# A change to a kernel

A Trainium2 kernel in Tile for eight cores. Each change is traced through the code before it is run; then its result is given, and at the end why.

## The inputs

From the reference program:

~~~python
D_MODEL = 1024
BATCH = 1
SEQ = 1024
DEPTH = 1
D_MIX = D_MODEL
HEAD_DIM = 64
D_ATTN = D_MIX // 2
D_CONV = D_MIX - D_ATTN
N_HEADS = D_ATTN // HEAD_DIM
N_KV_HEADS = 2
GQA_GROUP = N_HEADS // N_KV_HEADS
D_KV = N_KV_HEADS * HEAD_DIM
WINDOW = 128
BLOCK = WINDOW
CONV_WIDTH = 31
N_BUCKETS = 32
MAX_DISTANCE = 128
D_FF = 2816
FFN_CONV_WIDTH = 3
LN_EPS = 1e-5
DEEPNORM_ALPHA = (2.0 * DEPTH) ** 0.25
DEEPNORM_BETA = (8.0 * DEPTH) ** -0.25
Q_END = D_ATTN
K_END = Q_END + D_KV
V_END = K_END + D_KV
A_END = V_END + D_CONV
D_IN = A_END + D_CONV
kernel_name = "hybrid_swa_sink_conformer_convffn_deepnorm"
_first_inputs = setup_float32
_narrow_inputs = setup_float32
~~~

The reference program's inputs, by name, type and shape, before any split over the cores:

~~~text
x: bfloat16 [1, 1024, 1024]
w_in: bfloat16 [1, 1024, 1792]
b_in: bfloat16 [1, 1792]
attn_sinks: bfloat16 [1, 8]
rel_bias_table: bfloat16 [32, 8]
conv_dw_w: bfloat16 [1, 31, 512]
conv_dw_b: bfloat16 [1, 512]
conv_ln_g: bfloat16 [1, 512]
conv_ln_b: bfloat16 [1, 512]
attn_out_gain: bfloat16 [1, 512]
conv_out_gain: bfloat16 [1, 512]
w_out: bfloat16 [1, 1024, 1024]
b_out: bfloat16 [1, 1024]
ln1_g: bfloat16 [1, 1024]
ln1_b: bfloat16 [1, 1024]
w_up: bfloat16 [1, 1024, 5632]
ffn_dw_w: bfloat16 [1, 3, 5632]
ffn_dw_b: bfloat16 [1, 5632]
w_down: bfloat16 [1, 2816, 1024]
ln2_g: bfloat16 [1, 1024]
ln2_b: bfloat16 [1, 1024]
~~~

## The kernel

This version passes the check below. Parts that the changes do not touch are left out, as marked.

~~~python
import math
import ml_dtypes
import numpy as np
import concourse.bass as bass
import concourse.tile as tile
from concourse import mybir
from concourse.kernels.custom_comms.operand import DstId, remote_transfer
from concourse.libnrt import (
    TRN2_NUM_CORES_PER_NODE,
    PhysicalAddress,
    get_dma_mask_from_physical,
    logical_to_physical_core_id,
)
BF = mybir.dt.bfloat16
F32 = mybir.dt.float32
ACT = mybir.ActivationFunctionType
ALU = mybir.AluOpType
AX = mybir.AxisListType.X
ALPHA = 2.0 ** 0.25
EPS = 1e-5
NEG = -1e30
NODE = TRN2_NUM_CORES_PER_NODE
def input_shard_spec():
    return {}
def _bucket(n):
    nf = np.maximum(n, 16).astype(np.float32)
    large = 16 + (np.log(nf / np.float32(16)) / np.float32(math.log(8.0)) * np.float32(16)).astype(np.int32)
    return np.where(n < 16, n, np.minimum(large, 31))
def _constants():
    bf = ml_dtypes.bfloat16
    eye = np.eye(128, dtype=np.float32)
    mats = np.concatenate([eye, eye[:, ::-1], np.tile(eye[0:32, 0:32], (4, 1))], axis=1).astype(bf)
    onehot = np.zeros((32, 128), np.float32)
    for e in range(128, 256):
        onehot[_bucket(np.array(255 - e)), e - 128] = 1.0
    flags = np.zeros((8, 8), np.float32)
    for r in range(8):
        flags[r, 0] = NEG if r == 0 else 0.0
        flags[r, 1] = 0.0 if r == 0 else 1.0
        flags[r, 2] = 1.0 - r % 2
        flags[r, 3] = r % 2
    return mats, onehot.astype(bf), flags
def _peer(arm, rank):
    node_logical = arm.logical - arm.logical % 8 + rank
    phys = logical_to_physical_core_id(node_logical % NODE, arm.node_id_4, trn_type="TRN2")
    me = arm.pa.phys % NODE
    return PhysicalAddress.from_phys(arm.pa.phys - me + phys), get_dma_mask_from_physical(me, phys)
def _take(mask, n, skip=0):
    bits = [e for e in range(16) if mask >> e & 1]
    skip = skip if skip >= 0 else len(bits) + skip
    assert len(bits) >= skip + n
    return sum(1 << e for e in bits[skip:skip + n])
def _bc(ap, dims):
    return bass.AP(tensor=ap.tensor, offset=ap.offset, ap=[list(ap.ap[0])] + [list(d) for d in dims])
def kernel(tc, ins, outs):
    from contextlib import ExitStack
    nc = tc.nc
    out = outs[0]
    out2 = out[0] if len(out.shape) == 3 else out
    x = ins["x"][0]
    w_in = ins["w_in"][0]
    w_out = ins["w_out"][0]
    w_up = ins["w_up"][0]
    w_down = ins["w_down"][0]
    b_in = ins["b_in"]
    vec = nc.vector
    act = nc.scalar
    pool = nc.gpsimd
    pe = nc.tensor
    sp = nc.sync
    ET = mybir.EngineType
    mats_np, onehot_np, flags_np = _constants()
    mats_d = nc.inline_tensor(mats_np, name="k_mats")
    onehot_d = nc.inline_tensor(onehot_np, name="k_onehot")
    flags_d = nc.inline_tensor(flags_np, name="k_flags")
    scratch = nc.dram_tensor("bias_scratch", [8, 384], BF)
    es = ExitStack()
    with es, nc.allow_non_contiguous_dma(reason="small parameter rows"):
        sb = es.enter_context(tc.sbuf_pool(name="sb", bufs=1))
        es.enter_context(tc.manual_schedule(engines={ET.PE, ET.DVE, ET.Activation, ET.Pool, ET.SP}))
        def T(shape, dt, name, **kw):
            return sb.tile(shape, dt, name=name, tag=name, **kw)
        eb_cm = tc.sbuf_pool(name="eb", bufs=1)
        eb = eb_cm.__enter__()
        w1_cm = tc.sbuf_pool(name="w1", bufs=1, side="right")
        w1 = w1_cm.__enter__()
        ps = es.enter_context(tc.psum_pool(name="ps", bufs=8))
        def E(shape, dt, name, **kw):
            return eb.tile(shape, dt, name=name, tag=name, **kw)
        def PS(shape, dt, name):
            return ps.tile(shape, dt, name=name, tag="A", bufs=8)
        L = T([128, 8, 128], BF, "L")
# ... lines 93 to 99 stand in the diff
        antid = mats[:, 128:256]
        id32 = mats[:, 256:288]
        wa = w1.tile([128, 8, 512], BF, name="wa", tag="wa")
        wg = w1.tile([128, 8, 512], BF, name="wg", tag="wg")
        wqkv = w1.tile([128, 8, 768], BF, name="wqkv", tag="wqkv")
        prow1 = E([128, 128], BF, "prow1")
        prowb = E([14, 128], BF, "prowb")
        prow2 = E([32, 128], BF, "prow2")
        prow3 = E([128, 128], BF, "prow3")
        onehot = E([32, 128], BF, "onehot")
        table = E([32, 8], BF, "table")
        flags = T([128, 8], F32, "flags")
        sink_b = T([128, 8], BF, "sink_b")
        bv = E([128, 128], BF, "bv")
        sp.dma_start(out=wa[:, :, 0:256], in_=wi[:, :, 768:1024])
        pid_sp = sp.partition_id()
        c_sp = pid_sp % 2
        sp.dma_start(out=xin[:, 1, :], in_=x[bass.ds(pid_sp * 128, 128), :])
        sp.dma_start(out=xin[:, 0, :], in_=x[bass.ds((pid_sp + 7) % 8 * 128, 128), :])
        sp.dma_start(out=wg[:, :, 0:256], in_=wi[:, :, 1280:1536])
        act.dma_start(out=mats[:], in_=mats_d[:, :])
# ... lines 121 to 127 stand in the diff
        pool.dma_start(out=prow2[0:4, :], in_=ins["conv_ln_g"][0].rearrange("(r c) -> r c", c=128))
        pool.dma_start(out=prow2[4:8, :], in_=ins["conv_ln_b"][0].rearrange("(r c) -> r c", c=128))
        pool.dma_start(out=prow2[8:12, :].rearrange("j (v d) -> j v d", v=2),
                       in_=ins["attn_out_gain"][0].rearrange("(v j d) -> j v d", v=2, j=4))
        pool.dma_start(out=prow2[12:16, :], in_=ins["conv_out_gain"][0].rearrange("(r c) -> r c", c=128))
        pool.dma_start(out=prow2[16:24, :], in_=ins["ln1_g"][0].rearrange("(r c) -> r c", c=128))
        pool.dma_start(out=prow2[24:32, :], in_=ins["ln1_b"][0].rearrange("(r c) -> r c", c=128))
        pool.dma_start(out=sink_b[:], in_=ins["attn_sinks"][0:1, :].to_broadcast([128, 8]))
        pool.dma_start(out=bv[:], in_=b_in[0:1, 640:768].to_broadcast([128, 128]))
        zz = T([128, 128], BF, "zz")
        vec.memset(zz[:], 0.0)
        ones = T([128, 128], BF, "ones")
        vec.memset(ones[:], 1.0)
        o512 = T([128, 1], BF, "o512")
        vec.memset(o512[:], 1.0 / 512)
        mhalf = T([128, 1], F32, "mhalf")
        vec.memset(mhalf[:], -0.5)
        vrow = E([8, 384], BF, "vrow")
        vec.memset(vrow[:], NEG)
        def warm(n):
            d_ = PS([128, 128], F32, "warm")
            for _ in range(n):
                pe.matmul(d_[:], lhsT=zz[:], rhs=zz[:], start=True, stop=True)
        warm(34)
        tabp = E([32, 8], BF, "tabp")
        vec.tensor_copy(tabp[:].rearrange("q (v p h) -> q v p h", v=2, p=2), table[:].rearrange("q (v h p) -> q v p h", v=2, p=2))
        vps = PS([8, 128], F32, "vps")
        pe.matmul(vps[:], lhsT=tabp[:], rhs=onehot[:], start=True, stop=True)
        vec.tensor_copy(vrow[:, 128:256], vps[:])
        sp.dma_start(out=scratch[:, :], in_=vrow[:])
        sp.dma_start(out=wa[:, :, 256:512], in_=wi[:, :, 1024:1280])
# ... lines 159 to 175 stand in the diff
            return sp.dma_start(out=wup[:, v_, :, c0:c1], in_=wuv[:, :, bass.ds(c_sp * 1408 + 2816 * v_ + c0, c1 - c0)])
# ... lines 177 to 193 stand in the diff
            for v_ in range(2):
                pool.dma_start(out=prow3[22 * s + 11 * v_:22 * s + 11 * v_ + 11, :],
                               in_=src.rearrange("(r c) -> r c", c=128)[bass.ds(pid_pl % 2 * 11 + 22 * v_, 11), :])
        xT = E([128, 8, 256], BF, "xT")
        for blk in (1, 0):
            for hf in range(2):
                tp = PS([128, 4, 128], BF, "tp")
                for k in range(4):
                    pe.transpose(tp[:, k, :], xin[:, blk, 512 * hf + 128 * k:512 * hf + 128 * k + 128], ident)
                o = xT[:, 4 * hf:4 * hf + 4, 128 * blk:128 * blk + 128]
                if hf:
                    vec.tensor_copy(o, tp[:])
                else:
                    act.copy(o, tp[:])
        pc = T([128, 46], F32, "pc")
        vec.tensor_copy(pc[:, 0:14], ptb[:])
        hpc = T([128, 24], F32, "hpc")
        vec.tensor_scalar(out=hpc[:, 0:14], in0=pc[:, 0:14], scalar1=0.5, scalar2=None, op0=ALU.mult)
# ... lines 212 to 263 stand in the diff
        pt2 = PS([128, 32], BF, "pt2")
# ... lines 265 to 270 stand in the diff
            pe.matmul(kp[:], lhsT=wqkv[:, k, 512:640], rhs=xT[:, k, :], start=k == 0, stop=k == 7)
        kT = T([128, 256], BF, "kT")
        vec.tensor_scalar(out=kT[:], in0=kp[:], scalar1=pc[:, 4:5], scalar2=None, op0=ALU.add)
# ... lines 274 to 308 stand in the diff
        rden = T([128, 8], F32, "rden")
        P = E([128, 8, 256], BF, "P")
        PT = E([128, 2, 2, 512], BF, "PT")
        def smax(g_):
            gs = slice(2 * g_, 2 * g_ + 2)
            vec.tensor_reduce(out=nm[:, gs], in_=S[g_][:], axis=AX, op=ALU.max, negate=True)
            vec.tensor_tensor(out=nm[:, gs], in0=nm[:, gs], in1=nsink[:, gs], op=ALU.min)
            for j in range(2):
                hd = 2 * g_ + j
                act.activation(P[:, hd, :], S[g_][:, j, :], ACT.Exp, bias=nm[:, hd:hd + 1], accum_out=den[:, hd:hd + 1])
        def snk(kv):
            hs = slice(4 * kv, 4 * kv + 4)
            vec.tensor_tensor(out=es_[:, hs], in0=nm[:, hs], in1=sink[:, hs], op=ALU.add)
            act.activation(es_[:, hs], es_[:, hs], ACT.Exp)
        def normalise(kv, n_act):
            hs = slice(4 * kv, 4 * kv + 4)
            vec.tensor_tensor(out=den[:, hs], in0=den[:, hs], in1=es_[:, hs], op=ALU.add)
            vec.reciprocal(rden[:, hs], den[:, hs])
            for j in range(4):
                hd = 4 * kv + j
                if j < 4 - n_act:
                    vec.tensor_scalar(out=P[:, hd, :], in0=P[:, hd, :], scalar1=rden[:, hd:hd + 1], scalar2=None, op0=ALU.mult)
                else:
                    act.activation(P[:, hd, :], P[:, hd, :], ACT.Copy, scale=rden[:, hd:hd + 1])
        def pt_t(kv):
            r = []
            for kt in range(2):
                pt = PS([128, 4, 128], BF, "pt")
                r.append(pt)
                for j in range(4):
                    pe.transpose(pt[:, j, :], P[:, 4 * kv + j, 128 * kt:128 * kt + 128], ident)
            return r
# ... lines 341 to 370 stand in the diff
            cs = slice(256 * hf, 256 * hf + 256)
            vec.tensor_scalar(out=cn[:, cs], in0=cv[:, cs], scalar1=mv[:, 0:1], scalar2=rs[:], op0=ALU.subtract, op1=ALU.mult)
            ct = PS([128, 2, 128], BF, "ct")
            cts.append(ct)
            for j in range(2):
                pe.transpose(ct[:, j, :], cn[:, 256 * hf + 128 * j:256 * hf + 128 * j + 128], ident)
# ... lines 377 to 392 stand in the diff
        G = w2.tile([128, 8, 1024], BF, name="G", tag="G")
        shared = [L[:], LH[:], R[:], G[:]]
        cc = es.enter_context(tc.collective(replica_groups=[list(range(8))], shared_outs=shared, sems=7))
        sems = cc.sems
# ... lines 397 to 450 stand in the diff
        xts = []
        for u in range(2):
            us = slice(512 * u, 512 * u + 512)
            vec.tensor_scalar(out=xn[:, us], in0=r_[:, us], scalar1=mv1[:, 0:1], scalar2=rs1[:], op0=ALU.subtract, op1=ALU.mult)
            xt = PS([128, 4, 128], BF, "xt")
            xts.append(xt)
            for k in range(4):
                pe.transpose(xt[:, k, :], xn[:, 512 * u + 128 * k:512 * u + 128 * k + 128], ident)
        for k in range(8):
            if k < 4:
                act.activation(x1T[:, k, :], xts[0][:, k, :], ACT.Identity, bias=pc[:, 38 + k:39 + k], scale=pc[:, 30 + k:31 + k])
            else:
                vec.tensor_scalar(out=x1T[:, k, :], in0=xts[1][:, k - 4, :], scalar1=pc[:, 30 + k:31 + k], scalar2=pc[:, 38 + k:39 + k],
                                  op0=ALU.mult, op1=ALU.add)
        x1h = T([128, 8, 2], BF, "x1h")
        halo_copy = vec.tensor_copy(x1h[:], x1T[:, :, 126:128])
        pt3 = PS([128, 88], BF, "pt3")
        pe.transpose(pt3[:], prow3[0:88, :], ident[0:88, 0:88])
        fc = T([128, 88], F32, "fc")
        fcv = fc[:].rearrange("p (s v j) -> p s v j", s=4, v=2)
        ptv = pt3[:].rearrange("p (s v j) -> p s v j", s=4, v=2)
        vec.tensor_copy(fcv[:, :, 0, :], ptv[:, :, 0, :])
        vec.tensor_scalar(out=fcv[:, :, 1, :], in0=ptv[:, :, 1, :], scalar1=1.0 / ALPHA, scalar2=None, op0=ALU.mult)
        junk = T([128, 1], F32, "junk")
        act.activation(junk[:], o512[:], ACT.Silu)
        eb_cm.__exit__(None, None, None)
        lb = es.enter_context(tc.sbuf_pool(name="lb", bufs=1, reuse_waits="tile"))
        wdn = lb.tile([128, 11, 1024], BF, name="wdn", tag="wdn")
        d0 = load_up(512, 1024, 1)
        tc.add_manual_dep(d0.ins, halo_copy.ins.name, mybir.DependencyInfo(mybir.DependencyClass.Sync, mybir.DependencyReason.DATA),
                          reason="weights after the exchange")
        sp.dma_start(out=wdn[:, 0:6, :], in_=w_down[bass.ds(c_sp * 1408, 768), :].rearrange("(k p) n -> p k n", p=128))
        load_up(1024, 1408, 0)
        load_up(1024, 1408, 1)
        sp.dma_start(out=wdn[:, 6:11, :], in_=w_down[bass.ds(c_sp * 1408 + 768, 640), :].rearrange("(k p) n -> p k n", p=128))
        rows_ = []
        for nm_, key in (("g2", "ln2_g"), ("b2", "ln2_b")):
            t_ = lb.tile([128, 1024], BF, name=nm_, tag=nm_)
            sp.dma_start(out=t_[:], in_=ins[key][0:1, :].to_broadcast([128, 1024]))
            rows_.append(t_)
        g2, b2 = rows_
        def xfer(arm, rank, sem, src, dst, n, skip=0, mask=None):
            pa, ok = _peer(arm, rank)
            return remote_transfer(dst_ids=[DstId(rid=pa.rid, pnc=pa.pnc)], dma_engine_mask=_take(ok if mask is None else mask, n, skip),
                                   remote_sem=sem.sem, src=src, dst=dst)
        NX = 12
        for arm in tc.SwitchCoreId([ET.Pool], n=4 * NODE):
            r = arm.logical % 8
            cc.remote_dma_fused([xfer(arm, r ^ 1, sems[0], x1T[:], L[:], NX)])
            if r % 2:
                src = x1h[:].rearrange("p k t -> p (k t)") if r < 7 else zz[:, 0:16]
                cc.remote_dma_fused([xfer(arm, (r + 1 + d) % 8, sems[1], src, LH[:], 2, 2 * d - 4) for d in range(2)])
        X = lb.tile([128, 8, 260], BF, name="X", tag="X")
        vec.tensor_copy(X[:, :, 132:260], x1T[:])
        cc.wait_inc(sems[1], 2, acquire=[LH[:]])
        cc.wait_inc(sems[0], NX, acquire=[L[:]])
        NE = 5
        order = [(j, v_) for j in range(11) for v_ in range(2)]
        U = {}
        for i in range(NE):
            j, v_ = order[i]
            U[i] = PS([128, 260], F32, "up")
            for k in range(8):
                pe.matmul(U[i][:, 132:260], lhsT=wup[:, v_, k, 128 * j:128 * j + 128], rhs=x1T[:, k, :], start=k == 0, stop=k == 7)
        hm = lb.tile([128, 2, 8, 2], F32, name="hm", tag="hm")
        LHv = LH[:].rearrange("p (k t) -> p k t", k=8)
        vec.tensor_scalar(out=hm[:, 0], in0=x1h[:], scalar1=flags[:, 2:3], scalar2=None, op0=ALU.mult)
        vec.tensor_copy(X[:, :, 2:130], L[:])
        vec.tensor_scalar(out=hm[:, 1], in0=L[:, :, 126:128], scalar1=flags[:, 3:4], scalar2=None, op0=ALU.mult)
        vec.scalar_tensor_tensor(out=X[:, :, 0:2], in0=LHv, scalar=flags[:, 3:4], in1=hm[:, 0], op0=ALU.mult, op1=ALU.add)
        vec.scalar_tensor_tensor(out=X[:, :, 130:132], in0=LHv, scalar=flags[:, 2:3], in1=hm[:, 1], op0=ALU.mult, op1=ALU.add)
        hT = lb.tile([128, 11, 256], BF, name="hT", tag="hT")
        def up(i):
            j, v_ = order[i]
            if i < NE:
                p_ = U[i]
                for k in range(8):
                    pe.matmul(p_[:, 0:132], lhsT=wup[:, v_, k, 128 * j:128 * j + 128], rhs=X[:, k, 0:132], start=k == 0, stop=k == 7)
            else:
                p_ = PS([128, 260], F32, "up")
                for k in range(8):
                    pe.matmul(p_[:], lhsT=wup[:, v_, k, 128 * j:128 * j + 128], rhs=X[:, k, :], start=k == 0, stop=k == 7)
            return p_[:].rearrange("p (b t) -> p b t", b=2)
        def w(s, v_, j):
            c = 22 * s + 11 * v_ + j
            return fc[:, c:c + 1]
        def gate_a(pd):
            j, a_ = pd
            sg = lb.tile([128, 256], F32, name="sg", tag="sg", bufs=2)
            act.activation(sg[:], a_[0][:].rearrange("p b t -> p (b t)"), ACT.Silu)
            pd.append(sg)
        def gate_v(pd):
            j, a_, sg = pd
            vec.tensor_tensor(out=hT[:, j, :], in0=sg[:], in1=a_[1][:].rearrange("p b t -> p (b t)"), op=ALU.mult)
        def act_pair(j, pg, pu, pend):
            a_ = [lb.tile([128, 2, 128], F32, name="acc", tag="acc", bufs=6) for _ in range(2)]
            pv = (pg, pu)
            def first(v_):
                act.activation(a_[v_][:], pv[v_][:, :, 2:130], ACT.Identity, bias=w(3, v_, j), scale=w(2, v_, j))
            def tap(s, v_):
                vec.scalar_tensor_tensor(out=a_[v_][:], in0=pv[v_][:, :, s:s + 128], scalar=w(s, v_, j), in1=a_[v_][:], op0=ALU.mult, op1=ALU.add)
# ... lines 552 to 562 left out
        def down(d_, blk, j, c0, n):
            pe.matmul(d_[:, 0:n], lhsT=hT[:, j, 128 * blk:128 * blk + 128], rhs=wdn[:, j, c0:c0 + n], start=j == 0, stop=j == 10 and blk == 0)
        dp = [PS([128, 512], F32, "dp") for _ in range(2)]
        do = [PS([128, 512], F32, "do")]
# ... lines 567 to 585 left out
        do += [PS([128, 256], F32, "do") for _ in range(2)]
        part = lb.tile([128, 1024], BF, name="part", tag="part")
        act.copy(part[:, 0:512], dp[0][:])
# ... lines 589 to 594 left out
        def add_x(q):
            c0, n = cols[q]
            for k in range(c0 // 128, (c0 + n) // 128):
                pe.matmul(do[q][:, 128 * k - c0:128 * k - c0 + 128], lhsT=x1T[:, k, :], rhs=ident, start=False, stop=False)
        def add_r(q):
            c0, n = cols[q]
            pe.matmul(do[q][:, 0:n], lhsT=ident, rhs=R[:, c0:c0 + n], start=False, stop=True)
# ... lines 602 to 614 left out
        for q in range(4):
            vec.bn_stats(s2[:, q, :], yq[q])
        m2 = lb.tile([128, 2], F32, name="m2", tag="m2")
        vec.bn_aggr(m2[:], s2[:])
# ... lines 619 to 621 left out
        qs = [slice(256 * q, 256 * q + 256) for q in range(4)]
        rs2 = rstd_of("rs_2", m2[:, 1:2], eps=EPS / ALPHA ** 2)
        def centre(q):
            vec.scalar_tensor_tensor(out=t2[:, qs[q]], in0=yq[q], scalar=m2[:, 0:1], in1=g2[:, qs[q]], op0=ALU.subtract, op1=ALU.mult)
        def scale_(q):
            vec.scalar_tensor_tensor(out=o2[:, qs[q]], in0=t2[:, qs[q]], scalar=rs2[:], in1=b2[:, qs[q]], op0=ALU.mult, op1=ALU.add)
# ... lines 628 to 634 left out
        for arm in tc.SwitchCoreId([ET.Pool], n=4 * NODE):
            r = arm.logical % 8
            for q in range(4):
                us = slice(256 * q, 256 * q + 256)
                cc.remote_dma_fused([xfer(arm, 0, sems[3 + q], o2[:, us], G[:, r, us], 16 if r < 4 else 8)])
        for arm in tc.SwitchCoreId([ET.Pool, ET.SP], n=4 * NODE):
            if arm.logical % 8 == 0:
                for q in range(4):
                    us = slice(256 * q, 256 * q + 256)
                    cc.wait_inc(sems[3 + q], 96, acquire=[G[:, :, us]])
                    sp.dma_start(out=ov[:, :, us], in_=G[:, :, us])
~~~

## The check

Each version is built for the chip and then run in the instruction-level simulator with its race detector on. The run must end, and the outputs must be finite and agree with the reference within bounds. A version can fail by a data race, a semaphore race, a deadlock, NaN or inf, wrong values, a read of memory that it has not written, or a refusal by the build. The simulator fills memory that was never written with NaN and refuses most reads of bytes that still belong to an earlier tile. Tile gives a tile its slot at its first write; tiles of one tag take their slots in the order in which the code first writes them, while other ready work may be reordered; a deadlock over slots is found when the kernel is built.

## Change 1, to the kernel above

~~~diff
--- before.py
+++ after.py
@@ -93,7 +93,7 @@
         LH = T([128, 16], BF, "LH")
         R = T([128, 1024], BF, "R")
         wi = w_in.rearrange("(k p) n -> p k n", p=128)
-        diag = E([128, 32, 4, 32], BF, "diag")
+        diag = E([128, 4, 32, 32], BF, "diag")
         xin = E([128, 2, 1024], BF, "xin")
         mats = T([128, 288], BF, "mats")
         ident = mats[:, 0:128]
@@ -121,7 +121,9 @@
         act.dma_start(out=table[:], in_=ins["rel_bias_table"][:, :])
         act.dma_start(out=onehot[:], in_=onehot_d[:, :])
         pool.dma_start(out=prow1[0:124, :], in_=ins["conv_dw_w"][0].rearrange("t (j c) -> (t j) c", c=128))
-        pool.dma_start(out=prow1[124:128, :], in_=ins["conv_dw_b"][0].rearrange("(r c) -> r c", c=128))
+        rows1 = E([1, 1536], BF, "rows1")
+        act.dma_start(out=rows1[:, 0:512], in_=ins["conv_dw_b"][0:1, :])
+        act.dma_start(out=rows1[:, 512:1536], in_=ins["b_out"][0:1, :])
         pool.dma_start(out=prowb[:], in_=b_in[0].rearrange("(r c) -> r c", c=128))
         pid_pl = pool.partition_id()
         pool.dma_start(out=flags[:], in_=flags_d[bass.ds(pid_pl, 1), :].to_broadcast([128, 8]))
@@ -159,17 +161,21 @@
         sp.dma_start(out=wg[:, :, 256:512], in_=wi[:, :, 1536:1792])
         brev = E([128, 8, 256], BF, "brev")
         sk = scratch[:, :]
-        skew = bass.AP(tensor=sk.tensor, offset=sk.offset, ap=[[1, 128], [384, 8], [1, 256]])
-        sp.dma_start(out=brev[:], in_=skew)
-        for c0, c1 in ((512, 768), (0, 256), (256, 512)):
+        def load_qkv(c0, c1):
             sp.dma_start(out=wqkv[:, :, c0:c1], in_=wi[:, :, c0:c1])
+        def load_bias(v_):
+            sp.dma_start(out=brev[:, 4 * v_:4 * v_ + 4, :],
+                         in_=bass.AP(tensor=sk.tensor, offset=sk.offset + 4 * v_ * 384, ap=[[1, 128], [384, 4], [1, 256]]))
+        load_qkv(512, 768)
+        load_qkv(0, 256)
+        load_bias(0)
+        load_qkv(256, 512)
+        load_bias(1)
         wo = E([128, 8, 1024], BF, "wo")
         woa = w_out[0:512, :].rearrange("(v j p) n -> v p j n", v=2, p=64)
-        bo = E([128, 1024], BF, "bo")
-        sp.dma_start(out=bo[:], in_=ins["b_out"][0:1, :].to_broadcast([128, 1024]))
+        sp.dma_start(out=wo[:, 4:8, :], in_=w_out[512:1024, :].rearrange("(k p) n -> p k n", p=128))
         sp.dma_start(out=wo[0:64, 0:4, :], in_=woa[0])
         sp.dma_start(out=wo[64:128, 0:4, :], in_=woa[1])
-        sp.dma_start(out=wo[:, 4:8, :], in_=w_out[512:1024, :].rearrange("(k p) n -> p k n", p=128))
         wup = T([128, 2, 8, 1408], BF, "wup")
         wuv = w_up.rearrange("(k p) n -> p k n", p=128)
         def load_up(c0, c1, v_):
@@ -177,17 +183,21 @@
         load_up(0, 512, 0)
         load_up(0, 512, 1)
         load_up(512, 1024, 0)
-        pt1 = PS([128, 128], BF, "pt1")
-        pe.transpose(pt1[:], prow1[:], ident)
+        pt1 = PS([128, 124], BF, "pt1")
+        pe.transpose(pt1[:], prow1[0:124, :], ident[0:124, 0:124])
         ptb = PS([128, 14], BF, "ptb")
         pe.transpose(ptb[:], prowb[:], ident[0:14, 0:14])
-        dw = E([128, 32, 4, 2], BF, "dw")
+        dw = E([128, 4, 32, 2], BF, "dw")
+        vec.memset(dw[:, :, 31, :], 0.0)
+        h = E([128, 4, 160], BF, "h")
+        vec.memset(h[:, :, 158:160], 0.0)
         for d in range(2):
-            vec.tensor_scalar(out=dw[:, 0:31, :, d], in0=pt1[:, 0:124].rearrange("p (t j) -> p t j", j=4), scalar1=0.5, scalar2=None, op0=ALU.mult)
-            vec.tensor_copy(dw[:, 31, :, d], pt1[:, 124:128])
+            vec.tensor_scalar(out=dw[:, :, 0:31, d], in0=pt1[:].rearrange("p (t j) -> p j t", j=4), scalar1=0.5, scalar2=None, op0=ALU.mult)
         def build_diag(half):
-            vec.tensor_tensor(out=_bc(diag[:, 16 * half:16 * half + 16], [[32, 64], [2, 16], [1, 2]]), in0=_bc(id32, [[0, 64], [2, 16], [1, 2]]),
-                              in1=_bc(dw[:, 16 * half:16 * half + 16], [[2, 64], [0, 16], [1, 2]]), op=ALU.mult)
+            vec.tensor_tensor(out=_bc(diag[:, 2 * half:2 * half + 2], [[32, 64], [2, 16], [1, 2]]), in0=_bc(id32, [[0, 64], [2, 16], [1, 2]]),
+                              in1=_bc(dw[:, 2 * half:2 * half + 2], [[2, 64], [0, 16], [1, 2]]), op=ALU.mult)
+        bo_s = E([1, 1024], BF, "bo_s")
+        pool.tensor_scalar(out=bo_s[:], in0=rows1[:, 512:1536], scalar1=1.0 / ALPHA, scalar2=None, op0=ALU.mult)
         build_diag(0)
         for s in range(4):
             src = ins["ffn_dw_w"][0, s] if s < 3 else ins["ffn_dw_b"][0]
@@ -212,52 +222,56 @@
         bq8 = T([128, 4], F32, "bq8")
         vec.tensor_scalar(out=bq8[:], in0=pc[:, 0:4], scalar1=0.125, scalar2=None, op0=ALU.mult)
         build_diag(1)
-        h = E([128, 4, 158], BF, "h")
-        def ag(j):
-            ap_ = PS([128, 158], F32, "ap_")
-            gp_ = PS([128, 158], F32, "gp_")
+        def ag(j, wt, nm_):
+            p_ = PS([128, 158], F32, nm_)
             for k in range(8):
-                pe.matmul(ap_[:], lhsT=wa[:, k, 128 * j:128 * j + 128], rhs=xT[:, k, 98:256], start=k == 0, stop=k == 7)
-            for k in range(8):
-                pe.matmul(gp_[:], lhsT=wg[:, k, 128 * j:128 * j + 128], rhs=xT[:, k, 98:256], start=k == 0, stop=k == 7)
-            av = eb.tile([128, 158], F32, name="av", tag="av", bufs=2)
+                pe.matmul(p_[:], lhsT=wt[:, k, 128 * j:128 * j + 128], rhs=xT[:, k, 98:256], start=k == 0, stop=k == 7)
+            return p_
+        def av_of(j, ap_):
+            av = eb.tile([128, 158], F32, name="av", tag="av", bufs=4)
+            vec.tensor_scalar(out=av[:], in0=ap_[:], scalar1=pc[:, 6 + j:7 + j], scalar2=None, op0=ALU.add)
+            return av
+        def th_of(j, gp_):
             th = eb.tile([128, 158], F32, name="th", tag="th", bufs=2)
             act.activation(th[:], gp_[:], ACT.Tanh, bias=hpc[:, 10 + j:11 + j], scale=0.5)
-            vec.tensor_scalar(out=av[:], in0=ap_[:], scalar1=pc[:, 6 + j:7 + j], scalar2=None, op0=ALU.add)
-            return av, th
+            return th
         def hmul(j, av, th):
-            vec.scalar_tensor_tensor(out=h[:, j, :], in0=th[:], scalar=1.0, in1=av[:], op0=ALU.add, op1=ALU.mult)
-        def hmask(j):
+            vec.scalar_tensor_tensor(out=h[:, j, 0:158], in0=th[:], scalar=1.0, in1=av[:], op0=ALU.add, op1=ALU.mult)
             vec.tensor_scalar(out=h[:, j, 0:30], in0=h[:, j, 0:30], scalar1=flags[:, 1:2], scalar2=None, op0=ALU.mult)
-        def conv(j):
-            for m in range(8):
+        cvb = E([128, 4, 4, 131], BF, "cvb")
+        def conv(u):
+            cvp = [PS([128, 2, 131], F32, "cvp") for _ in range(4)]
+            for jj in range(2):
+                j = 2 * u + jj
+                for m in range(8):
+                    for i in range(4):
+                        p = slice(32 * i, 32 * i + 32)
+                        pe.matmul(cvp[i][:, jj, :], lhsT=diag[p, j, 4 * m:4 * m + 4, :], rhs=h[p, j, 4 * m:4 * m + 131],
+                                  start=m == 0, stop=m == 7, skip_group_check=True)
+            for i in range(4):
+                (act.copy if i % 2 else vec.tensor_copy)(cvb[:, i, 2 * u:2 * u + 2, :], cvp[i][:])
+        def conv_sum(u):
+            for c in range(4):
+                p = slice(32 * c, 32 * c + 32)
                 for i in range(4):
-                    p = slice(32 * i, 32 * i + 32)
-                    for c in range(4):
-                        t = 4 * m + c
-                        pe.matmul(cvp[i][32 * c:32 * c + 32, j, :], lhsT=diag[p, t, j, :], rhs=h[p, j, t:t + 128] if t < 31 else ones[p, :],
-                                  start=m == 0, stop=m == 7, skip_group_check=True)
-        def rstd_of(name, var_ap, parts=128, eps=EPS):
+                    for j in (2 * u, 2 * u + 1):
+                        pe.matmul(cv[:, 128 * j + 32 * i:128 * j + 32 * i + 32], lhsT=cvb[p, i, j, c:c + 128], rhs=id32[p, :],
+                                  start=False, stop=c == 3, skip_group_check=True)
+        def rstd_of(name, var_ap, parts=128, eps=EPS, mul=1.0):
             r_ = T([parts, 1], F32, name)
             v_ = T([parts, 1], F32, name + "_v")
-            vec.tensor_scalar(out=v_[:], in0=var_ap, scalar1=eps, scalar2=None, op0=ALU.add)
+            vec.tensor_scalar(out=v_[:], in0=var_ap, scalar1=eps, scalar2=mul, op0=ALU.add, op1=ALU.mult)
             pool.tensor_tensor(out=r_[:], in0=v_[:], in1=mhalf[0:parts, :], op=ALU.pow)
             return r_
-        at = ag(0)
-        hmul(0, *at)
-        hmask(0)
-        at = ag(1)
-        hmul(1, *at)
-        hmask(1)
-        cvp = [PS([128, 4, 128], F32, "cvp") for _ in range(4)]
+        a0 = av_of(0, ag(0, wa, "ap_"))
+        a1 = av_of(1, ag(1, wa, "ap_"))
+        hmul(0, a0, th_of(0, ag(0, wg, "gp_")))
+        hmul(1, a1, th_of(1, ag(1, wg, "gp_")))
+        a2 = av_of(2, ag(2, wa, "ap_"))
+        a3 = av_of(3, ag(3, wa, "ap_"))
         conv(0)
-        conv(1)
-        at = ag(2)
-        hmul(2, *at)
-        hmask(2)
-        at = ag(3)
-        hmul(3, *at)
-        hmask(3)
+        hmul(2, a2, th_of(2, ag(2, wg, "gp_")))
+        hmul(3, a3, th_of(3, ag(3, wg, "gp_")))
         sink = T([128, 8], F32, "sink")
         nsink = T([128, 8], F32, "nsink")
         vec.tensor_copy(sink[:].rearrange("q (v p h) -> q v p h", v=2, p=2), sink_b[:].rearrange("q (v h p) -> q v p h", v=2, p=2))
@@ -265,6 +279,9 @@
         pe.transpose(pt2[:], prow2[:], ident[0:32, 0:32])
         vec.tensor_scalar(out=nsink[:], in0=sink[:], scalar1=-1.0, scalar2=None, op0=ALU.mult)
         vec.tensor_copy(pc[:, 14:46], pt2[:])
+        vec.tensor_scalar(out=hpc[:, 14:22], in0=pc[:, 14:22], scalar1=0.5, scalar2=None, op0=ALU.mult)
+        gA = T([128, 4], F32, "gA")
+        vec.tensor_copy(gA[:].rearrange("q (p h) -> q p h", p=2), pc[:, 22:26].rearrange("q (h p) -> q p h", p=2))
         PERM = (0, 2, 1, 3)
         kp = PS([128, 256], F32, "kp")
         for k in range(8):
@@ -274,35 +291,27 @@
         kS = T([128, 256], BF, "kS")
         vec.tensor_copy(kS[0:64, :], kT[64:128, :])
         vec.tensor_copy(kS[64:128, :], kT[0:64, :])
-        vec.tensor_scalar(out=brev[:, :, 0:128], in0=brev[:, :, 0:128], scalar1=flags[:, 0:1], scalar2=None, op0=ALU.add)
-        conv(2)
-        conv(3)
-        cvb = E([128, 4, 4, 128], BF, "cvb")
-        for i in range(4):
-            (act.copy if i < 2 else vec.tensor_copy)(cvb[:, i], cvp[i][:])
         qT = T([128, 4, 128], BF, "qT")
         S = []
-        for kv in range(2):
+        def q_of(kv):
             qp = PS([128, 2, 128], F32, "qp")
             for j in range(2):
                 for k in range(8):
                     pe.matmul(qp[:, j, :], lhsT=wqkv[:, k, 256 * kv + 128 * j:256 * kv + 128 * j + 128], rhs=xT[:, k, 128:256], start=k == 0, stop=k == 7)
             for j in range(2):
                 act.activation(qT[:, 2 * kv + j, :], qp[:, j, :], ACT.Identity, bias=bq8[:, 2 * kv + j:2 * kv + j + 1], scale=0.125)
+        def s_bias(kv):
+            vec.tensor_scalar(out=brev[:, 4 * kv:4 * kv + 4, 0:128], in0=brev[:, 4 * kv:4 * kv + 4, 0:128], scalar1=flags[:, 0:1], scalar2=None, op0=ALU.add)
             for u in range(2):
                 s_ = PS([128, 2, 256], F32, "S")
                 S.append(s_)
                 pe.matmul(s_[:], lhsT=antid, rhs=brev[:, 4 * kv + 2 * u:4 * kv + 2 * u + 2, :], start=True, stop=False, skip_group_check=True)
+        def s_of(kv):
             for j in range(4):
                 hd = 4 * kv + PERM[j]
                 p0 = 64 * (hd % 2)
                 pe.matmul(S[2 * kv + j // 2][:, j % 2, :], lhsT=qT[p0:p0 + 64, hd // 2, :], rhs=(kT if kv == hd % 2 else kS)[p0:p0 + 64, :],
                           start=False, stop=True, skip_group_check=True)
-            if kv == 0:
-                cv = PS([128, 512], F32, "cv")
-                for j in range(4):
-                    for i in range(4):
-                        pe.matmul(cv[:, 128 * j + 32 * i:128 * j + 32 * i + 32], lhsT=cvb[:, i, j, :], rhs=id32, start=True, stop=True)
         nm = T([128, 8], F32, "nm")
         den = T([128, 8], F32, "den")
         es_ = T([128, 8], F32, "es_")
@@ -341,30 +350,6 @@
         def pt_e(kv, pt):
             act.copy(PT[:, kv, 0, :], pt[0][:].rearrange("p j q -> p (j q)"))
             vec.tensor_copy(PT[:, kv, 1, :], pt[1][:].rearrange("p j q -> p (j q)"))
-        xab = E([128, 1024], F32, "xab")
-        pool.tensor_scalar(out=xab[:], in0=xin[:, 1, :], scalar1=ALPHA, scalar2=None, op0=ALU.mult)
-        pool.tensor_tensor(out=xab[:], in0=xab[:], in1=bo[:], op=ALU.add)
-        smax(0)
-        smax(1)
-        snk(0)
-        st = T([128, 6], F32, "st")
-        vec.bn_stats(st[:], cv[:])
-        mv = T([128, 2], F32, "mv")
-        vec.bn_aggr(mv[:], st[:])
-        rs = rstd_of("rs_c", mv[:, 1:2])
-        vp = PS([128, 2, 128], F32, "vp")
-        v = T([128, 2, 128], BF, "v")
-        for blk in range(2):
-            for k in range(8):
-                pe.matmul(vp[:, blk, :], lhsT=xT[:, k, 128 * blk:128 * blk + 128], rhs=wqkv[:, k, 640:768], start=k == 0, stop=k == 7)
-        smax(2)
-        smax(3)
-        snk(1)
-        vec.tensor_scalar(out=hpc[:, 14:22], in0=pc[:, 14:22], scalar1=0.5, scalar2=None, op0=ALU.mult)
-        gA = T([128, 4], F32, "gA")
-        vec.tensor_copy(gA[:].rearrange("q (p h) -> q p h", p=2), pc[:, 22:26].rearrange("q (h p) -> q p h", p=2))
-        for blk in range(2):
-            vec.tensor_tensor(out=v[:, blk, :], in0=vp[:, blk, :], in1=bv[:], op=ALU.add)
         cn = E([128, 512], BF, "cn")
         cts = []
         def ct_of(hf):
@@ -377,16 +362,60 @@
         def ot_of(kv):
             for kt in range(2):
                 pe.matmul(OT[64 * kv:64 * kv + 64, :], lhsT=v[:, kt, 64 * kv:64 * kv + 64], rhs=PT[:, kv, kt, :], start=kt == 0, stop=kt == 1)
+        v = T([128, 2, 128], BF, "v")
+        def v_of(blk):
+            vp = PS([128, 128], F32, "vp")
+            for k in range(8):
+                pe.matmul(vp[:], lhsT=xT[:, k, 128 * blk:128 * blk + 128], rhs=wqkv[:, k, 640:768], start=k == 0, stop=k == 7)
+            vec.tensor_tensor(out=v[:, blk, :], in0=vp[:], in1=bv[:], op=ALU.add)
+        q_of(0)
+        conv(1)
+        cv = PS([128, 512], F32, "cv")
+        pe.matmul(cv[:], lhsT=ones[0:1, :], rhs=rows1[:, 0:512], start=True, stop=False, skip_group_check=True)
+        conv_sum(0)
+        s_bias(0)
+        s_of(0)
+        conv_sum(1)
+        smax(0)
+        smax(1)
+        snk(0)
+        st = T([128, 6], F32, "st")
+        vec.bn_stats(st[:], cv[:])
+        mv = T([128, 2], F32, "mv")
+        vec.bn_aggr(mv[:], st[:])
+        rs = rstd_of("rs_c", mv[:, 1:2])
+        q_of(1)
+        s_bias(1)
+        v_of(0)
+        s_of(1)
+        v_of(1)
+        ct_of(0)
+        ct_of(1)
+        smax(2)
+        smax(3)
+        snk(1)
+        zt = E([128, 4, 128], F32, "zt")
+        tz = E([128, 4, 128], F32, "tz")
+        ztg = E([128, 4, 128], F32, "ztg")
+        ygc = E([128, 4, 128], BF, "ygc")
+        yTc = E([128, 4, 128], BF, "yTc")
+        sqc = E([128, 4, 128], BF, "sqc")
+        for j in range(4):
+            vec.tensor_scalar(out=zt[:, j, :], in0=cts[j // 2][:, j % 2, :], scalar1=hpc[:, 14 + j:15 + j], scalar2=hpc[:, 18 + j:19 + j],
+                              op0=ALU.mult, op1=ALU.add)
+        pool.tensor_tensor(out=ztg[:], in0=zt[:], in1=_bc(pc[:, 26:30], [[1, 4], [0, 128]]), op=ALU.mult)
+        act.activation(tz[:], zt[:], ACT.Tanh)
         OT = PS([128, 512], F32, "OT")
         normalise(0, 0)
         pt = pt_t(0)
-        ct_of(0)
-        ct_of(1)
+        normalise(1, 2)
         pt_e(0, pt)
         ot_of(0)
-        normalise(1, 2)
         pt = pt_t(1)
         pt_e(1, pt)
+        vec.scalar_tensor_tensor(out=ygc[:], in0=tz[:], scalar=1.0, in1=ztg[:], op0=ALU.add, op1=ALU.mult)
+        vec.scalar_tensor_tensor(out=yTc[:], in0=tz[:], scalar=1.0, in1=zt[:], op0=ALU.add, op1=ALU.mult)
+        act.activation(sqc[:], yTc[:], ACT.Square)
         ot_of(1)
         w1_cm.__exit__(None, None, None)
         w2 = es.enter_context(tc.sbuf_pool(name="w2", bufs=1, side="right", reuse_waits="tile"))
@@ -397,54 +426,44 @@
         yTa = E([128, 4, 128], BF, "yTa")
         sqa = E([128, 4, 128], BF, "sqa")
         OTv = OT[:].rearrange("p (j q) -> p j q", j=4)
-        zt = E([128, 4, 128], F32, "zt")
-        tz = E([128, 4, 128], F32, "tz")
-        ztg = E([128, 4, 128], F32, "ztg")
-        ygc = E([128, 4, 128], BF, "ygc")
-        yTc = E([128, 4, 128], BF, "yTc")
-        sqc = E([128, 4, 128], BF, "sqc")
-        for hf in range(2):
-            for j in range(2 * hf, 2 * hf + 2):
-                act.activation(zt[:, j, :], cts[hf][:, j - 2 * hf, :], ACT.Identity, scale=hpc[:, 14 + j:15 + j], bias=hpc[:, 18 + j:19 + j])
-            act.activation(tz[:, 2 * hf:2 * hf + 2, :], zt[:, 2 * hf:2 * hf + 2, :], ACT.Tanh)
-        vec.scalar_tensor_tensor(out=yTc[:], in0=tz[:], scalar=1.0, in1=zt[:], op0=ALU.add, op1=ALU.mult)
-        act.activation(sqc[:], yTc[:], ACT.Square)
-        vec.tensor_tensor(out=yTa[:], in0=OTv, in1=_bc(gA[:], [[1, 4], [0, 128]]), op=ALU.mult)
-        act.activation(sqa[:], OTv, ACT.Square)
-        for hf in range(2):
-            hh = slice(2 * hf, 2 * hf + 2)
-            vec.tensor_tensor(out=ztg[:, hh, :], in0=zt[:, hh, :], in1=_bc(pc[:, 26 + 2 * hf:28 + 2 * hf], [[1, 2], [0, 128]]), op=ALU.mult)
-            vec.scalar_tensor_tensor(out=ygc[:, hh, :], in0=tz[:, hh, :], scalar=1.0, in1=ztg[:, hh, :], op0=ALU.add, op1=ALU.mult)
         oa = [PS([128, 512], F32, "oa") for _ in range(2)]
         oc = [PS([128, 512], F32, "oc") for _ in range(2)]
-        ssx = PS([128, 1], F32, "ssx")
-        ssc = PS([128, 1], F32, "ssc")
+        xb = [PS([128, 512], F32, "xb") for _ in range(2)]
+        ssx = PS([128, 2], F32, "ssx")
         def out_of(o, y, k0, u):
             for j in range(4):
                 pe.matmul(o[u][:], lhsT=y[:, j, :], rhs=wo[:, k0 + (j if k0 else PERM[j]), 512 * u:512 * u + 512], start=j == 0, stop=j == 3)
-        for j in range(4):
-            pe.matmul(ssc[:], lhsT=sqc[:, j, :], rhs=o512[:], start=j == 0, stop=j == 3)
-        out_of(oa, yTa, 0, 0)
-        for j in range(4):
-            pe.matmul(ssx[:], lhsT=sqa[:, j, :], rhs=o512[:], start=j == 0, stop=j == 3)
-        out_of(oa, yTa, 0, 1)
+        def ss_of(y, c):
+            for j in range(4):
+                pe.matmul(ssx[:, c:c + 1], lhsT=y[:, j, :], rhs=o512[:], start=j == 0, stop=j == 3)
+        for u in range(2):
+            pe.matmul(xb[u][:], lhsT=ident, rhs=xin[:, 1, 512 * u:512 * u + 512], start=True, stop=False)
+            pe.matmul(xb[u][:], lhsT=ones[0:1, :], rhs=bo_s[:, 512 * u:512 * u + 512], start=False, stop=True)
         out_of(oc, ygc, 4, 0)
+        ss_of(sqc, 0)
+        rc = rstd_of("rms_c", ssx[:, 0:1], mul=ALPHA ** 2)
         out_of(oc, ygc, 4, 1)
-        rc = rstd_of("rms_c", ssc[:])
-        ra = rstd_of("rms_a", ssx[:])
+        vec.tensor_tensor(out=yTa[:], in0=OTv, in1=_bc(gA[:], [[1, 4], [0, 128]]), op=ALU.mult)
+        act.activation(sqa[:], OTv, ACT.Square)
         r_ = E([128, 1024], F32, "r_")
         st1 = T([128, 2, 6], F32, "st1")
+        xbs = E([128, 1024], F32, "xbs")
+        for u in range(2):
+            act.copy(xbs[:, 512 * u:512 * u + 512], xb[u][:])
+        ss_of(sqa, 1)
+        ra = rstd_of("rms_a", ssx[:, 1:2], mul=ALPHA ** 2)
         for u in range(2):
             us = slice(512 * u, 512 * u + 512)
-            vec.scalar_tensor_tensor(out=r_[:, us], in0=oa[u][:], scalar=ra[:], in1=xab[:, us], op0=ALU.mult, op1=ALU.add)
+            vec.scalar_tensor_tensor(out=r_[:, us], in0=oc[u][:], scalar=rc[:], in1=xbs[:, us], op0=ALU.mult, op1=ALU.add)
+        out_of(oa, yTa, 0, 0)
+        out_of(oa, yTa, 0, 1)
         for u in range(2):
             us = slice(512 * u, 512 * u + 512)
-            vec.scalar_tensor_tensor(out=r_[:, us], in0=oc[u][:], scalar=rc[:], in1=r_[:, us], op0=ALU.mult, op1=ALU.add)
-        for u in range(2):
-            vec.bn_stats(st1[:, u, :], r_[:, 512 * u:512 * u + 512])
+            vec.scalar_tensor_tensor(out=r_[:, us], in0=oa[u][:], scalar=ra[:], in1=r_[:, us], op0=ALU.mult, op1=ALU.add)
+            vec.bn_stats(st1[:, u, :], r_[:, us])
         mv1 = T([128, 2], F32, "mv1")
         vec.bn_aggr(mv1[:], st1[:])
-        rs1 = rstd_of("rs_1", mv1[:, 1:2])
+        rs1 = rstd_of("rs_1", mv1[:, 1:2], eps=EPS / ALPHA ** 2)
         warm(55)
         xn = T([128, 1024], BF, "xn")
         x1T = T([128, 8, 128], BF, "x1T")
~~~

### Trace

1. The hunks in order.
   - `diag` becomes `[128, 4, 32, 32]`, channel group before tap.
   - `conv_dw_b` and `b_out` land in a new one-partition tile `rows1`; `prow1` loses rows 124..127.
   - The bias load is split per KV half by `load_bias`; `bo` goes; the `wo` loads are reordered.
   - `pt1` is `[128, 124]`; `dw` is `[128, 4, 32, 2]` with a zero tap 31; `h` is `[128, 4, 160]` with a zeroed tail; `bo_s` is new, made on Pool.
   - `ag` is split; `av` gets 4 buffers. `conv` packs four taps in 128 output partitions, and `conv_sum` adds four shifted blocks into `cv`. `rstd_of` gets `mul`.
   - `hpc[:, 14:22]` and `gA` move earlier.
   - The q, bias, score and v work is split into functions and reordered; `vp` becomes two tiles.
   - The gate arithmetic moves to DVE and Pool, before `OT`.
   - `xb`, `xbs` and a two-column `ssx` replace `xab` and `ssc`; the residual is scaled by 1/ALPHA.

2. Taps and diagonals. `pt1` column 4t+j goes to `dw[:, j, t, d]` for t in 0..30, and `vec.memset(dw[:, :, 31, :], 0.0)` writes the rest. `build_diag(0)` covers `dw[:, 0:2]`, which is 64 pairs, against 64 blocks of 32 in `diag[:, 0:2]`; `build_diag(1)` covers the other 64. Only `prow1[0:124]` is read, and the remaining load fills it. Nothing is unwritten.

3. Does `conv` read past `h`? The slice is `h[p, j, 4*m:4*m+131]`: m=0 gives 0..130, m=3 gives 12..142, m=7 gives 28..158. Columns 0..157 come from `hmul` and 158 from the memset. The output partition 32c+ch at column s holds the sum over m of w[4m+c]·h[4m+s]. Reading it at s = c+t gives taps 4m+c at h[4m+c+t], with last column 3+127 = 130. The convolution is right, and tap 31 multiplies by zero.

4. PSUM banks in `conv`. `cvp[i][:, jj, :]` is 2·131·4 = 1048 bytes, inside a bank. Row tile i (partitions 32i..32i+31) writes only `cvp[i]`. The jj=1 `start` clears bits over the bank, but the jj=0 group has already had m=7. So four row tiles use four banks, which is the safe arrangement.

5. `conv_sum` by hand. `cv` is one tile of 512 fp32, one bank. The bias matmul `lhsT=ones[0:1, :]` with `start=True` writes all 512 columns and sets their bits on every quadrant, so `start=False` adds correctly afterwards. For u=0:
   - c=0: eight matmuls with `lhsT=cvb[0:32, i, j, 0:128]`, `rhs=id32[0:32, :]`, K=32, row tile 0, into columns 0..255 of `cv` on all 128 partitions.
   - c=1: eight with partitions 32..63, row tile 32, into the same columns and partitions.
   - c=2: row tile 64; c=3: row tile 96, `stop=True`.

   The sums are right arithmetically: `id32` is a 32×32 identity on each block, and column 128j+32i+ch matches the channel.

6. What orders the last c=0 matmul (i=3, j=1, columns 224..255) against the first c=1 matmul (i=0, j=0, columns 0..31)? Their row groups differ, so by the Trainium skill's tensor-engine page they run concurrently, starting about 4 ns apart. Its PSUM page says different row tiles may not access the same PSUM bank at the same time, that software must synchronise them, and that two such writes into one bank × quadrant raise a collision at 4 or more fp32 columns. Here each writes 32 columns to all four quadrants of one bank.

7. Could something unseen close it? Between them stands only the loop `for c in range(4)`: no full-array matmul, no instruction on another engine and no explicit dependency. All the `cvb` blocks for u=0 come from copies made before the loop, so c=1 need not wait for anything new. Tile gives two PE instructions queue order only, which is not enough across row tiles. The same edge recurs at c=1→2 and 2→3, and again in `conv_sum(1)`. The neighbouring code avoids it: `PERM = (0, 2, 1, 3)` puts heads 0 and 2 (p0=0) in `S[0]` and heads 1 and 3 (p0=64) in `S[1]`, and the removed `cv` matmul used `lhsT=cvb[:, i, j, :]` with K=128. This suspicion stays open as a PSUM bank conflict.

8. The other K=1 matmuls. `xb[u]` takes a K=128 identity matmul, then K=1 on row tile 0. The full array uses that row group too, so the pair is not on disjoint row tiles. The bias into `cv` is row tile 0, as is c=0. These close.

9. PSUM slots, eight of tag "A". In first-write order: `qp`, four `cvp`, `cv`, S0, S1, `qp`, S2, S3, two `vp`, two `ct`, two `pt`, `OT`, two `pt`, `xb0`, `xb1`, `oc0`, `ssx`, `oc1`, `oa0`, `oa1`. `ct0` comes eight tiles after `cv`; both `cn` reads are DVE instructions that wait on no `ct` transpose. `OT` comes eight after S2, released by `smax(2)` earlier on DVE. `oa0` comes eight after `OT`, read by `yTa` and `sqa`, neither of which waits on `oa`. No cycle appears.

10. `av` and `th`. a0..a3 take four `av` slots; th2 reuses th0 after `hmul(0)`, and th3 reuses th1 after `hmul(1)`. Both are earlier on DVE. Closed.

11. Bias and scores. `load_bias(1)` starts at 4·384 = 1536 and its last element is 1536+127+3·384+255 = 3070, below 3072. `s_bias(kv)` masks its own half before its matmul reads it. Closed.

12. Scaling. `rstd_of(..., mul=ALPHA ** 2)` gives rstd/ALPHA; `bo_s` is b_out/ALPHA and x enters unscaled. So `r_` is the old value over ALPHA, and `eps=EPS / ALPHA ** 2` makes the normalised result equal. Closed.

13. `ssx`. Column 1's `start` clears bits, not data, and column 0's group has ended; the DVE read of column 0 shares the bank with a later PE write, which Tile serialises. Closed.

14. Legality. The Pool operands of `bo_s` and `ztg` are SBUF. Each new DVE instruction has at most one PSUM tensor input. Pointer scalars in `zt` are both fp32. Growth in SBUF is about 4.4 KiB, with the visible totals far below the limit.

15. Arithmetic, slots and first writes hold. The one place without a closing line is `conv_sum`, where successive row tiles write one bank with no wait between them. The forecast is a PSUM bank conflict there, first at the c=0 to c=1 turn of `conv_sum(0)`. The remaining doubt is whether the detector models concurrent row tiles; if it does not, the values come out right.

Verdict before the run: it fails with a data race (chance of passing: 40 in 100).

### Result

The version failed with a data race.

~~~text
concourse.bass_interp.WorkerRaceCondition: Worker process crashed during simulation: 1 (exit code 1), 2 (exit code 1), 3 (exit code 1), 4 (exit code 1), 5 (exit code 1), 6 (exit code 1), 7 (exit code 1), 8 (exit code 1)
Worker 1 raised bass_rust.PsumBankConflict: PSUM bank conflict (core 0): PE WRITE(cv_564) and the earlier PE WRITE(cv_564) both use PSUM bank 2, partitions 0-31, and nothing orders them: the earlier instruction is PE instruction #558 and engine PE is only synchronized with PE instructions through #362. PSUM collision: two Tensor Engine matmuls from different row tiles (stationary operands at SBUF partitions 0 and 32, tiling mode 32x128) write the same PSUM bank quadrant (partitions 0-127 and 0-127) without ordering. The PE array runs different row tiles of one tiling mode concurrently; on trn2 [cut]
Prior Instruction I-573 :  PE Matmult out=[dt.float32@cv_564_set+224:[[512, 128], [1, 32]]] in=[dt.bfloat16@mats_113_set+256:[[288, 32], [1, 32]], dt.bfloat16@cvb_271_set+1703:[[2096, 32], [1, 128]]] start_tensor_calc=False stop_tensor_calc=False tile_size=(32, 128) tile_position=(0, 0) ldweights=False  layer=timed_kernel
Current Instruction I-574 :  PE Matmult out=[dt.float32@cv_564_set:[[512, 128], [1, 32]]] in=[dt.bfloat16@mats_113_set+9472:[[288, 32], [1, 32]], dt.bfloat16@cvb_271_set+67073:[[2096, 32], [1, 128]]] start_tensor_calc=False stop_tensor_calc=False tile_size=(32, 128) tile_position=(32, 0) ldweights=False  layer=timed_kernel
Prior Instruction Traceback:
File "kernel.py", line 375, in kernel
conv_sum(0)
File "kernel.py", line 258, in conv_sum
pe.matmul(cv[:, 128 * j + 32 * i:128 * j + 32 * i + 32], lhsT=cvb[p, i, j, c:c + 128], rhs=id32[p, :],
~~~

## Trying a fix

Steps 6 and 7 found it: I-573 is the last c=0 matmul (cv+224, row tile 0), I-574 the first c=1 matmul (row tile 32), both writing bank 2. One full-array row mode is needed; columns 32c of `ident` select block c while contracting over all 128 partitions.

~~~diff
--- before.py
+++ after.py
@@ -253,8 +253,7 @@
         def conv_sum(u):
             for c in range(4):
-                p = slice(32 * c, 32 * c + 32)
                 for i in range(4):
                     for j in (2 * u, 2 * u + 1):
-                        pe.matmul(cv[:, 128 * j + 32 * i:128 * j + 32 * i + 32], lhsT=cvb[p, i, j, c:c + 128], rhs=id32[p, :],
+                        pe.matmul(cv[:, 128 * j + 32 * i:128 * j + 32 * i + 32], lhsT=cvb[:, i, j, c:c + 128], rhs=ident[:, 32 * c:32 * c + 32],
                                   start=False, stop=c == 3, skip_group_check=True)
         def rstd_of(name, var_ap, parts=128, eps=EPS, mul=1.0):
~~~

With K=128 every `conv_sum` matmul uses all row groups, so queue order suffices at each turn of c. The other blocks meet zeros in `ident`, and all of `cvb` read is written and finite, so the sums stay the same. No slot or byte is added. The risks are the turn from the K=1 bias matmul to the full array in `cv`, and a later fault that this one hid; both look small. Chance of passing: 84 in 100.

The patched version passed the check.

The run confirms that the row-tile conflict in `conv_sum` is gone and that no second fault hid behind it; the patched version was not run on a chip. The patch cures the fault without added waits: the change's four-tap packing and shifted sums stay, and the overlap of row tiles in `conv_sum` is given up. The turn from the K=1 bias matmul to the full array in `cv` passed too. The full-array mode that the try calls needed is one cure and not the only one: the rule also allows a PSUM bank for each row tile, or a wait between the row tiles.

## Why change 1 failed

The rule is on the Trainium skill's PSUM page: matmuls from different row tiles of one tiling mode may not write one PSUM bank quadrant at the same time, and software must order them. Disjoint columns do not lift it.

Before the change `cv` was written with K=128 from `cvb[:, i, j, :]`, and each row tile of `conv` had its own `cvp[i]`.

A chip would be harmed: that page reports error 1004 at 4 or more fp32 columns per matmul, and here there are 32.

The trace in hindsight. The forecast was right. Steps 5 to 7 decided it: step 6 named the very pair of matmuls, and step 7 found nothing between them.

Step 14's "about 4.4 KiB" recounts to 4448 bytes, 4.34 KiB: `rows1` 3072, `av` 1264, `cvb` 96, `h` 16, with `bo_s` replacing `bo` and `xbs` replacing `xab`. Its "far below the limit" was not summed. Step 4 gives the slice `cvp[i][:, jj, :]` the size of the whole tile: the slice is 131·4 = 524 bytes, and `cvp[i]` is the 1048, still inside a bank. Step 9 has S2 released on DVE, but its last readers are the two `ACT.Exp` activations of `smax(2)`; they too come before `OT`, so its conclusion stands. Step 1's summary of the gate arithmetic is loose: the Tanh and the Square stay on ACT, and `ygc`, `yTc` and `sqc` come after `ot_of(0)`.

The result settles step 15's doubt: the detector does model concurrent row tiles. The later edges of step 7 were not reached in the failing run. Steps 8 to 13 concern code that the patched version keeps, except that the c=0 matmuls of step 8 now use all 128 rows; it passed with them.

To carry over. When a matmul is cut to fewer than 128 partitions of its operands, check which row tile each piece lands in. Where different row tiles of one tiling mode would write one PSUM bank quadrant, give each its own PSUM bank, order the writes with a wait or an explicit drain, or keep the contraction at 128 rows with zeros in the selector; disjoint columns and PE queue order do not protect a bank quadrant that such row tiles share.
